# A change to a kernel

A Trainium2 kernel in raw Bass. Each change is traced through the code before it is run; then its result is given, and at the end why.

## The inputs

From the reference program:

~~~python
D_MODEL = 1024
BATCH = 1
SEQ = 128
DEPTH = 2
DEC_BATCH = 1
DEC_SEQ = 512
PAST_LEN = 128
GRID_W = 64
Q_BLOCK = 128
EPS = 1e-6
ROPE_THETA = 10000.0
N_MLA = (DEPTH + 1) // 2
N_GQA = DEPTH // 2
MLA_HEADS = 16
MLA_NOPE = 64
MLA_ROPE = 32
MLA_V = 64
Q_LORA = 384
KV_LORA = 256
KV_DIM = KV_LORA + MLA_ROPE
MLA_SCALE = 1.0 / math.sqrt(MLA_NOPE + MLA_ROPE)
GQA_HEADS = 16
GQA_KV_HEADS = 4
GQA_GROUP = GQA_HEADS // GQA_KV_HEADS
GQA_HEAD_DIM = 64
GQA_SCALE = 1.0 / math.sqrt(GQA_HEAD_DIM)
N_GROUPS = 4
EXPERTS_PER_GROUP = 4
N_EXPERTS = N_GROUPS * EXPERTS_PER_GROUP
TOP_K = 2
EXPERT_FF = 256
kernel_name = "hybrid_mla_gqa_hmoe_diffusion_step"
_drawn_inputs = setup_inputs
def setup_inputs(seed: int = 0) -> dict:
    key = jax.random.key(seed)
    ks = iter(jax.random.split(key, 40))
    f32 = jnp.float32
    D = D_MODEL
    def nrm(shape, scale):
        return scale * jax.random.normal(next(ks), shape, f32)
    def gain(shape):
        return 1.0 + 0.05 * jax.random.normal(next(ks), shape, f32)
    return {
        "x_prompt": nrm((BATCH, SEQ, D), 1.0),
        "x_sample": nrm((DEC_BATCH, DEC_SEQ, D), 1.0),
        "cache_mla": nrm((DEC_BATCH, N_MLA, PAST_LEN, KV_DIM), 1.0),
        "cache_gqa": nrm((DEC_BATCH, N_GQA, PAST_LEN, 2, GQA_KV_HEADS, GQA_HEAD_DIM), 1.0),
        "c": nrm((DEC_BATCH, D), 1.0),
        "c_ctx": nrm((D,), 1.0),
        "ada_w": nrm((DEPTH, D, 6 * D), 0.5 * D ** -0.5),
        "ada_b": nrm((DEPTH, 6 * D), 0.01),
        "norm_mix": gain((DEPTH, D)),
        "norm_ffn": gain((DEPTH, D)),
        "mla_w_dq": nrm((N_MLA, D, Q_LORA), D ** -0.5),
        "mla_q_norm": gain((N_MLA, Q_LORA)),
        "mla_w_uq": nrm((N_MLA, Q_LORA, MLA_HEADS * (MLA_NOPE + MLA_ROPE)), Q_LORA ** -0.5),
        "mla_w_dkv": nrm((N_MLA, D, KV_DIM), D ** -0.5),
        "mla_kv_norm": gain((N_MLA, KV_LORA)),
        "mla_w_uk": nrm((N_MLA, KV_LORA, MLA_HEADS, MLA_NOPE), KV_LORA ** -0.5),
        "mla_w_uv": nrm((N_MLA, KV_LORA, MLA_HEADS, MLA_V), KV_LORA ** -0.5),
        "mla_w_o": nrm((N_MLA, MLA_HEADS * MLA_V, D), (MLA_HEADS * MLA_V) ** -0.5),
        "gqa_w_qkv": nrm((N_GQA, D, (GQA_HEADS + 2 * GQA_KV_HEADS) * GQA_HEAD_DIM), D ** -0.5),
        "gqa_q_norm": gain((N_GQA, GQA_HEAD_DIM)),
        "gqa_k_norm": gain((N_GQA, GQA_HEAD_DIM)),
        "gqa_w_o": nrm((N_GQA, GQA_HEADS * GQA_HEAD_DIM, D), (GQA_HEADS * GQA_HEAD_DIM) ** -0.5),
        "moe_w_group": nrm((DEPTH, D, N_GROUPS), D ** -0.5),
        "moe_b_group": nrm((DEPTH, N_GROUPS), 0.01),
        "moe_w_expert": nrm((DEPTH, D, N_EXPERTS), D ** -0.5),
        "moe_b_expert": nrm((DEPTH, N_EXPERTS), 0.01),
        "moe_w_gate": nrm((DEPTH, N_EXPERTS, D, EXPERT_FF), D ** -0.5),
        "moe_w_up": nrm((DEPTH, N_EXPERTS, D, EXPERT_FF), D ** -0.5),
        "moe_w_down": nrm((DEPTH, N_EXPERTS, EXPERT_FF, D), EXPERT_FF ** -0.5),
        "final_norm": gain((D,)),
    }
def setup_inputs(seed=0):
    import zlib
    import numpy as np
    out = dict(_drawn_inputs(seed))
    spreads = {}
    factors = {'cache_mla': 4.451,
     'cache_gqa': 5.08,
     'ada_b': 3.662,
     'mla_q_norm': 8.0,
     'gqa_q_norm': 8.0,
     'moe_b_group': 5.744,
     'moe_b_expert': 8.0}
    for name, (base, spread) in spreads.items():
        noise = np.random.default_rng([zlib.crc32(name.encode()), seed]).standard_normal(out[name].shape)
        drawn = base * np.exp(spread * noise) if base else spread * noise
        out[name] = __import__('jax').numpy.asarray(drawn.astype(out[name].dtype))
    for name, factor in factors.items():
        out[name] = (out[name] * factor).astype(out[name].dtype)
    return out
~~~

## The kernel

This version passes the check below. Parts that the changes do not touch are left out, as marked.

~~~python
from contextlib import ExitStack
import numpy as np
import concourse.bass as bass
from concourse import mybir
F32 = mybir.dt.float32
I32 = mybir.dt.int32
ALU = mybir.AluOpType
ACT = mybir.ActivationFunctionType
AX = mybir.AxisListType
ds = bass.ds
P = 128
D = 1024
KD = D // P
NTILE = 5
# ... lines 15 to 25 left out
NG, EPG = 4, 4
NE = NG * EPG
NR = NG + NE
FF = 256
TOK = NTILE * P
PAIRS = 2 * TOK
SLOT_TILES = (PAIRS - NE) // P + NE
# ... lines 33 to 35 left out
NSLOT = 4
# ... lines 37 to 40 left out
ROUNDS = (SLOT_TILES - 2) // 2
LOOPED = 2 * ROUNDS
MASKED = -3.0e38
C_ID, C_ONE, C_TRI, C_CM = 0, P, 2 * P, 3 * P
C_SM = C_CM + LAT * ROPE
C_CG = C_SM + LAT * ROPE
C_SG = C_CG + LAT * HD
# ... lines 48 to 54 stand in the diff
    return ap.unsqueeze(1).broadcast_to([ap.shape[0], n, ap.shape[1]])
def blast(ap, n):
    return ap.unsqueeze(2).broadcast_to([ap.shape[0], ap.shape[1], n])
def split(ap, a):
# ... lines 59 to 65 left out
R_M = R_FREE + NTILE * (NG + NE + NG + NE + 2 * EPG + 4 + NG + 2 * EPG + 2 * NE)
MATRICES = (("dq", "dkv", "uk", "uv", "uq0", "uq1", "wo0", "wo1"), ("qkv0", "qkv1", "qkv2", "gwo0", "gwo1"))
def program(nc, ctx, A, O):
    def sb(name, cols, dt=F32):
        return ctx.enter_context(nc.sbuf_tensor(name, [P, cols], dt))
    def split_rows(ap):
        return ap.rearrange("p (a b) -> p a b", b=P)
    sems = {}
    def S(name, layer=None):
        key = name if layer is None else f"{name}_{layer}"
        if key not in sems:
            sems[key] = ctx.enter_context(nc.semaphore(key))
        return sems[key]
    const = sb("const", C_END)
    X = sb("X", NTILE * D)
    vecb, colb = sb("vecb", P), sb("colb", VB_END)
    cond = sb("cond", 2 * KD)
    modc = sb("modc", 2 * 96)
    modt = sb("modt", P)
    mod_vec = sb("mod_vec", 4 * P)
    gate_rows = sb("gate_rows", 2 * D)
    zeros = sb("zeros", P)
    kvn_row, qkn_row = sb("kvn_row", KVL), sb("qkn_row", 2 * HD)
    rbias, rw = sb("rbias", 2 * NR), sb("rw", KD * NR)
    ring = sb("ring", NSLOT * SLOT)
    ssq, rstd, st = sb("ssq", NTILE), sb("rstd", NTILE), sb("st", 2 * NTILE)
    hst, hsum, hinv = sb("hst", HEADS), sb("hsum", HEADS), sb("hinv", HEADS)
# ... lines 93 to 101 stand in the diff
    def bank(b, n=BANK, at=0):
        return ps[:, b * BANK + at:b * BANK + at + n]
    def ar(at, n):
        return arena[:, at:at + n]
    def xt(t):
        return X[:, ds(t * D, D)]
# ... lines 108 to 119 left out
    e_xs, e_xsT = ar(14000, 2 * D), ar(16048, 2 * D)
    e_sil, e_hid, e_hidT, e_y = ar(18096, 2 * FF), ar(18608, 2 * FF), ar(19120, 2 * FF), ar(19632, 2 * D)
    e_g = ar(4 * D, 4 * D)
# ... lines 123 to 136 left out
    place, uses, order = {}, [0] * NSLOT, []
    def item(name):
        s = len(order) % NSLOT
        uses[s] += 1
        place[name] = (s, 32 * uses[s], len(order))
        order.append(name)
    def use_of(n):
        kind, l, t = order[n]
        if kind in ("gu", "dn"):
            return S("gu_done" if kind == "gu" else "y_done", l), t + 1
        if kind == "ada":
            return S("ada_made"), ADA_ITEMS * l + t + 1
        return S("ring_used"), sum(x[0] not in ("gu", "dn", "ada") for x in order[:n + 1])
    for l in range(2):
# ... lines 151 to 157 left out
        for n in range(-len(order) % NSLOT):
            item(("pad", l, n))
        item(("gu", l, 0))
        for t in range(SLOT_TILES):
            if t + 1 < SLOT_TILES:
                item(("gu", l, t + 1))
            item(("dn", l, t))
        for n in range(-len(order) % NSLOT):
            item(("pad", 2 + l, n))
# ... lines 167 to 175 stand in the diff
        eng.drain().then_inc(S("phase_over"), 1)
        eng.wait_ge(S("phase_over"), 4 * (n + 1))
    rows_of = {"dq": A["mla_w_dq"][0], "dkv": A["mla_w_dkv"][0], "uk": A["mla_w_uk"], "uv": A["mla_w_uv"],
# ... lines 179 to 182 left out
    inputs = [(const[:], A["const"]), (mod_vec[0:MODS, :], A["vec_m"]), (vecb[0:VB_END, :], A["vec_b"]),
              (X[:, 0:D], A["x_prompt"][0]), (split(X[:, D:], LAT), A["x_sample"][0].rearrange("(t p) n -> p t n", p=P)),
# ... lines 185 to 188 left out
    for l in range(2):
        inputs.append((rbias[:, l * NR:l * NR + NG], A["moe_b_group"][l:l + 1, :].broadcast_to([P, NG])))
        inputs.append((rbias[:, l * NR + NG:(l + 1) * NR], A["moe_b_expert"][l:l + 1, :].broadcast_to([P, NE])))
    block = ctx.enter_context(nc.Block())
# ... lines 193 to 200 stand in the diff
            kk = src.shape[0] // P
            w = split(ring[:, s * SLOT:s * SLOT + kk * cols], kk)
            src = src.rearrange("(k p) n -> p k n", p=P)
            ha = (kk + 1) // 2
            sp.dma_start(w[:, 0:ha], src[:, 0:ha, off:off + cols]).then_inc(S(f"ring_landed{s}"), 16)
            sp.dma_start(w[:, ha:kk], src[:, ha:kk, off:off + cols]).then_inc(S(f"ring_landed{s}"), 16)
        def load_gu(l, t, e):
            s = place[("gu", l, t)][0]
            w = split(ring[:, s * SLOT:(s + 1) * SLOT], KD)
            for m, name in enumerate(("moe_w_gate", "moe_w_up")):
                src = A[name][l][ds(e, 1)].rearrange("e (k p) n -> p (e k) n", p=P)
                sp.dma_start(w[:, :, m * FF:(m + 1) * FF], src).then_inc(S(f"ring_landed{s}"), 16)
        def load_dn(l, t, e):
            s = place[("dn", l, t)][0]
            w = split(ring[:, s * SLOT:s * SLOT + 2 * D], 2)
            src = A["moe_w_down"][l][ds(e, 1)].rearrange("e (k p) n -> p (e k) n", p=P)
            for k in range(2):
                sp.dma_start(w[:, k:k + 1], src[:, k:k + 1]).then_inc(S(f"ring_landed{s}"), 16)
# ... lines 219 to 225 stand in the diff
            for name in order:
                if name[0] == "pad" and name[1] == l:
                    s, _, n = place[name]
                    free(n)
                    sp.nop().then_inc(S(f"ring_landed{s}"), 32)
        for l in range(2):
            for n in range(ADA_ITEMS) if l == 0 else range(ADA_SPLIT[1], ADA_ITEMS):
                load(("ada", l, n), A["ada_w"][l], BANK, n * BANK)
            for n in MATRICES[l]:
                load((n, l, 0), rows_of[n.rstrip("012")], *cols_of[n])
            if l == 0:
# ... lines 237 to 243 stand in the diff
            e = expert_of(0)
# ... lines 245 to 251 stand in the diff
                load_gu(l, u + 1, e_next)
# ... lines 253 to 270 stand in the diff
            dst = O[0][0] if t == 0 else O[1][0, (t - 1) * P:t * P, :]
            sp.dma_start(dst, e_h[:, t * D:(t + 1) * D]).then_inc(S("results_stored"), 16)
        sp.wait_ge(S("results_stored"), 16 * NTILE)
    @block.gpsimd
    def _(pool):
        pool.memset(zeros[:], 0.0).then_inc(S("zero_made"), 1)
# ... lines 277 to 283 stand in the diff
        nc.gpsimd.tensor_copy(split(m_kT[64:96, :], HEADS), bmid(m_krT[64:96, :], HEADS)).then_inc(S("rope_keys"), 1)
        for l in range(2):
            meet(pool, 2 * l)
            pool.wait_ge(S("routed", l), 1)
# ... lines 288 to 304 stand in the diff
    @block.scalar
    def _(act):
        for dst, src in inputs:
            act.dma_start(dst, src).then_inc(S("inputs"), 16)
        act.wait_ge(S("cols_ready"), 1)
        act.activation(cond[:], colb[:, VB_COND:VB_COND + 2 * KD], ACT.Silu).then_inc(S("cond_ready"), 1)
# ... lines 311 to 351 left out
        def experts(l):
# ... lines 353 to 358 left out
            act.dma_start(split(rw[:], KD)[:, :, 0:NG], A["moe_w_group"][l].rearrange("(k p) n -> p k n", p=P))\
                .then_inc(S("router_landed", l), 16)
            act.dma_start(split(rw[:], KD)[:, :, NG:NR], A["moe_w_expert"][l].rearrange("(k p) n -> p k n", p=P))\
# ... lines 362 to 371 left out
            act.activation(r_ex, r_sh, ACT.Exp).then_inc(S("r_exp", l), 1)
            if l == 0:
                mod_out(1, *ADA_SPLIT)
# ... lines 375 to 399 stand in the diff
        def turned_m(t):
            j = t if t > 0 else 5 if t == 0 else 0
            act.wait_ge(S("turned", 0), t + 2)
# ... lines 403 to 432 left out
        def ql(it):
            act.activation(split(qls, 3), split(m_qlT, 3)[:, :, ds(it * P, P)], ACT.Copy).then_inc(S("ql_ready"), 1)
# ... lines 435 to 444 left out
        with act.Fori(0, LAT - 1) as i:
# ... lines 446 to 486 left out
        def q_stage_g(it):
            act.activation(split(qT[:, 0:D], 8), split(g_qT, 8)[:, :, ds(it * P, P)], ACT.Copy).then_inc(S("q_ready", 1), 1)
# ... lines 489 to 492 left out
        with act.Fori(0, LAT - 1) as i:
# ... lines 494 to 502 left out
    def _(dve):
# ... lines 504 to 507 left out
        def modulation(l):
            dve.wait_ge(S("mod_landed", l), 16)
            m = modt[0:MODS, :]
            nc.vector.tensor_tensor(m, m, mod_vec[0:MODS, l * P:(l + 1) * P], ALU.add)
            settle()
            nc.vector.scalar_tensor_tensor(m, m, const[0:MODS, C_SEL:C_SEL + 1], mod_vec[0:MODS, (2 + l) * P:(3 + l) * P],
                                           ALU.add, ALU.mult).then_inc(S("mod_ready", l), 1)
# ... lines 515 to 517 left out
        def row_stats(name):
            dve.wait_ge(S(f"{name}_squared"), NTILE)
            nc.vector.tensor_scalar(st[:, 0:NTILE], ssq[:], 1.0 / D, EPS, ALU.mult, ALU.add).then_inc(S(f"{name}_mean"), 1)
# ... lines 521 to 523 left out
        def norm(l, t):
            if t >= 2:
                dve.wait_ge(S("n_turned", l), t - 1)
            nc.vector.tensor_scalar(xn[l](t), xt(t), rstd[:, t:t + 1], None, ALU.mult).then_inc(S("xn_ready", l), 1)
        def mod_cols(l, t):
# ... lines 529 to 532 left out
            for k in range(KD):
                at = 96 * l + 48 * v + k
                last = nc.vector.tensor_scalar(hT[l](t)[:, k * P:(k + 1) * P], ps[:, k * P:(k + 1) * P],
                                               modc[:, at + 8:at + 9], modc[:, at:at + 1], ALU.mult, ALU.add)
            last.then_inc(S("hT_ready", l), 1)
        def rope(out0, out1, cs, sn):
            nc.vector.tensor_tensor(out0, cs[..., 0], sn[..., 1], ALU.subtract)
            return nc.vector.tensor_tensor(out1, sn[..., 0], cs[..., 1], ALU.add)
        def residual(l, it, kind):
            dve.wait_ge(S("mixed"), tiles_before(l, it) + 1)
            mix = ps[:, 6 * BANK:8 * BANK]
            nc.vector.tensor_tensor(mix, mix, gate_rows[:, kind * D:(kind + 1) * D], ALU.mult)
            settle()
            nc.vector.tensor_tensor(xt(it), xt(it), mix, ALU.add).then_inc(S("mix_out"), 1)
        def heads(l, it, keys, last_mix=None):
            past = tiles_before(l, it)
            for h in range(HEADS + 2):
                if h == 2 and last_mix:
                    last_mix()
                if h < HEADS:
                    dve.wait_ge(S("scored"), past * HEADS + h + 1)
                    nc.vector.tensor_reduce(hst[:, h:h + 1], scores(h, keys), AX.XY, ALU.max, negate=True)\
                        .then_inc(S("max_ready"), 1)
                if 0 <= h - 1 < HEADS:
# ... lines 557 to 560 left out
                    nc.vector.tensor_scalar(pbuf(j, keys), pbuf(j, keys), hinv[:, j:j + 1], None, ALU.mult)\
# ... lines 562 to 571 left out
        def post_m(t):
            dve.wait_ge(S("proj_squared", 0), t + 1)
            nc.vector.tensor_scalar(pst[:, 2:3], pst[:, 0:1], 1.0 / QL, EPS, ALU.mult, ALU.add)
            nc.vector.tensor_scalar(pst[:, 3:4], pst[:, 1:2], 1.0 / KVL, EPS, ALU.mult, ALU.add).then_inc(S("proj_mean", 0), 1)
# ... lines 576 to 582 left out
            nc.vector.tensor_scalar(m_ql[:, (t % 2) * QL:(t % 2 + 1) * QL], bank(2, QL), pst[:, 6:7], None, ALU.mult)
            nc.vector.scalar_tensor_tensor(key[:, 0:KVL], bank(3, KVL), pst[:, 7:8], kvn_row[:], ALU.mult, ALU.mult)
# ... lines 585 to 587 left out
            else:
                cs, sn = m_rope[:, 0:ROPE], m_rope[:, ROPE:2 * ROPE]
                at = (t - 1) * ROPE
                nc.vector.tensor_tensor(cs, pe_, const[:, C_CM + at:C_CM + at + ROPE], ALU.mult)
                nc.vector.tensor_tensor(sn, pe_, const[:, C_SM + at:C_SM + at + ROPE], ALU.mult)
# ... lines 593 to 596 left out
        def post_g(t):
# ... lines 598 to 601 left out
            nc.vector.tensor_tensor(g_a, qk, qk, ALU.mult)
            settle()
            nc.vector.tensor_reduce(pst[:, 0:20], split(g_a, heads_), AX.X, ALU.add)
            settle()
            nc.vector.tensor_scalar(pst[:, 20:40], pst[:, 0:20], 1.0 / HD, EPS, ALU.mult, ALU.add).then_inc(S("proj_mean", 1), 1)
# ... lines 607 to 609 left out
            nc.vector.tensor_tensor(split(qk, heads_), split(qk, heads_), blast(pst[:, 0:20], HD), ALU.mult)
            settle()
            nc.vector.tensor_tensor(split(qk[:, 0:NQ], HEADS), split(qk[:, 0:NQ], HEADS), bmid(qkn_row[:, 0:HD], HEADS), ALU.mult)
            last = nc.vector.tensor_tensor(split(qk[:, NQ:W], KVH), split(qk[:, NQ:W], KVH), bmid(qkn_row[:, HD:2 * HD], KVH),
                                           ALU.mult)
            if t > 0:
                at = (t - 1) * HD
                settle()
                nc.vector.tensor_tensor(split(g_a, heads_), split(qk, heads_), bmid(const[:, C_CG + at:C_CG + at + HD], heads_), ALU.mult)
                nc.vector.tensor_tensor(split(g_b, heads_), split(qk, heads_), bmid(const[:, C_SG + at:C_SG + at + HD], heads_), ALU.mult)
# ... lines 620 to 644 left out
        def q_stage(it):
            if not isinstance(it, int) or it:
                dve.wait_ge(S("q_out"), it + 1)
                pe_ = split(q_tok, HEADS)[:, :, NOPE:QD]
                cos = const[:, ds(it * ROPE + (C_CM - ROPE), ROPE)]
                sin = const[:, ds(it * ROPE + (C_SM - ROPE), ROPE)]
                nc.vector.tensor_tensor(split(q_cos, HEADS), pe_, bmid(cos, HEADS), ALU.mult)
                nc.vector.tensor_tensor(split(q_sin, HEADS), pe_, bmid(sin, HEADS), ALU.mult)
# ... lines 653 to 659 left out
        def attend(l, stage):
# ... lines 661 to 664 left out
            with dve.Fori(1, LAT) as i:
# ... lines 666 to 670 left out
        def routing(l):
            r4 = const[:, C_R4:C_R4 + NG]
            n = [R_FREE]
            def new(cols):
                n[0] += cols
                return e_r[:, n[0] - cols:n[0]]
# ... lines 677 to 679 left out
            T5 = NTILE
            lg, le = new(T5 * NG), new(T5 * NE)
            sc4, t80, ein, e2 = new(T5 * NG), new(T5 * NE), new(T5 * EPG), new(T5 * EPG)
            gm, m1, m2, mx = new(T5), new(T5), new(T5), new(T5)
            og, o1, o2 = new(T5 * NG), new(T5 * EPG), new(T5 * EPG)
            M1, M2, M = new(T5 * NE), new(T5 * NE), new(T5 * NE)
# ... lines 686 to 693 stand in the diff
            lo = split(bank(2, T5 * 32), T5)
            nc.vector.tensor_tensor(split(lg, T5), lo[:, :, 0:NG], bmid(rbias[:, l * NR:l * NR + NG], T5), ALU.add)
            op(nc.vector.tensor_tensor(split(le, T5), lo[:, :, NG:NR], bmid(rbias[:, l * NR + NG:(l + 1) * NR], T5), ALU.add))
            def first_max(oh, v, m):
                op(nc.vector.tensor_reduce(m, split(v, T5), AX.X, ALU.max))
                op(nc.vector.tensor_tensor(split(sc4, T5), split(v, T5), blast(m, NG), ALU.is_equal))
                op(nc.vector.tensor_tensor(split(sc4, T5), split(sc4, T5), bmid(r4, T5), ALU.mult))
                op(nc.vector.tensor_reduce(mx, split(sc4, T5), AX.X, ALU.max))
                op(nc.vector.tensor_tensor(split(oh, T5), split(sc4, T5), blast(mx, NG), ALU.is_equal))
            first_max(og, lg, gm)
            nc.vector.tensor_tensor(split(sh[:, 0:T5 * NG], T5), split(lg, T5), blast(gm, NG), ALU.subtract)
            op(nc.vector.tensor_tensor(t80.rearrange("p (x j) -> p x j", j=EPG), le.rearrange("p (x j) -> p x j", j=EPG),
                                       blast(og, EPG), ALU.mult))
            op(nc.vector.tensor_reduce(split(ein, T5), t80.rearrange("p (t g j) -> p t j g", t=T5, g=NG), AX.X, ALU.add))
            first_max(o1, ein, m1)
            op(nc.vector.scalar_tensor_tensor(e2, o1, MASKED, ein, ALU.mult, ALU.add))
            first_max(o2, e2, m2)
            nc.vector.tensor_tensor(sh[:, T5 * NG:], m2, m1, ALU.subtract).then_inc(S("shifted", l), 1)
            for oh, m in ((o1, M1), (o2, M2)):
                for g in range(NG):
                    nc.vector.tensor_tensor(m.rearrange("p (t g j) -> p t g j", t=T5, g=NG)[:, :, g], split(oh, T5),
                                            blast(split(og, T5)[:, :, g], EPG), ALU.mult)
            settle()
            nc.vector.tensor_tensor(M, M1, M2, ALU.add).then_inc(S("picked", l), 1)
            dve.wait_ge(S("ranked", l), 1)
            op(nc.vector.tensor_copy(rank, bank(3, T5 * NE)))
            nc.vector.tensor_copy(cnt, bank(3, NE, T5 * NE))
            for t in range(1, T5):
                settle()
                nc.vector.tensor_tensor(rank[:, t * NE:(t + 1) * NE], rank[:, t * NE:(t + 1) * NE], cnt, ALU.add)
                settle()
                nc.vector.tensor_tensor(cnt, cnt, bank(3, NE, (T5 + t) * NE), ALU.add)
            settle()
            op(nc.vector.tensor_scalar(nt, cnt, 0.0, None, ALU.is_gt))
            for k in range(1, NTILE):
                op(nc.vector.scalar_tensor_tensor(nt, cnt, float(k * P), nt, ALU.is_gt, ALU.add))
            src = nt
            for k, dst in ((1, cs), (2, c2), (4, cs), (8, c2)):
                nc.vector.tensor_copy(dst[:, 0:k], src[:, 0:k])
                op(nc.vector.tensor_tensor(dst[:, k:NE], src[:, k:NE], src[:, 0:NE - k], ALU.add))
                src = dst
# ... lines 735 to 751 stand in the diff
            op(nc.vector.scalar_tensor_tensor(den, ex[:, T5 * NG:], 1.0, den, ALU.add, ALU.mult))
            op(nc.vector.reciprocal(w_pair[:, 0:T5], den))
            op(nc.vector.tensor_tensor(w_pair[:, T5:], w_pair[:, 0:T5], ex[:, T5 * NG:], ALU.mult))
        w_pair = e_r[:, R_W:R_W + 2 * NTILE]
        def experts(l):
            row_stats(f"ffn{l}")
            dve.wait_ge(S("rows_e", l), 16 * 6)
            for t in range(NTILE):
                v = 0 if t == 0 else 1
                h = e_h[:, t * D:(t + 1) * D]
                nc.vector.scalar_tensor_tensor(h, xt(t), rstd[:, t:t + 1], e_row[:, 2 * v * D:(2 * v + 1) * D], ALU.mult, ALU.mult)
                settle()
                nc.vector.tensor_tensor(h, h, e_row[:, (2 * v + 1) * D:(2 * v + 2) * D], ALU.add).then_inc(S("h_ready", l), 1)
            routing(l)
            def xsT(t, u):
                dve.wait_ge(S("xs_used", l), t + 1)
                nc.vector.tensor_copy(e_xsT[:, (u % 2) * D:(u % 2 + 1) * D], ps[:, 0:D]).then_inc(S("xsT_ready", l), 1)
            def hid(t, u):
                dve.wait_ge(S("sil_ready", l), t + 1)
                c = slice((u % 2) * FF, (u % 2 + 1) * FF)
                nc.vector.tensor_tensor(e_hid[:, c], bank(2 + u % 2, FF, FF), e_sil[:, c], ALU.mult).then_inc(S("hid_ready", l), 1)
            def hidT(t, u):
                dve.wait_ge(S("hid_turned", l), t + 1)
                nc.vector.tensor_copy(e_hidT[:, (u % 2) * FF:(u % 2 + 1) * FF], bank(4, FF)).then_inc(S("hidT_ready", l), 1)
# ... lines 776 to 792 stand in the diff
                v = 0 if t == 0 else 1
                nc.vector.tensor_scalar(a, a, w_pair[:, t:t + 1], None, ALU.mult)
                settle()
                nc.vector.scalar_tensor_tensor(a, b, w_pair[:, NTILE + t:NTILE + t + 1], a, ALU.mult, ALU.add)
                settle()
                nc.vector.tensor_tensor(a, a, gate_rows[:, v * D:(v + 1) * D], ALU.mult)
                settle()
                nc.vector.tensor_tensor(xt(t), xt(t), a, ALU.add).then_inc(S("combined", l), 1)
# ... lines 801 to 812 left out
        for t in range(NTILE):
            nc.vector.scalar_tensor_tensor(e_h[:, t * D:(t + 1) * D], xt(t), rstd[:, t:t + 1], e_row[:, 0:D], ALU.mult, ALU.mult)\
                .then_inc(S("y_ready"), 1)
    @block.tensor
    def _(pe):
        mm = nc.tensor.matmul
        def turn(out, in_, rows=P):
            return nc.tensor.transpose(out, in_, ident[0:rows, 0:rows])
        pe.wait_ge(S("inputs"), 16 * len(inputs))
        turn(bank(7, VB_END), vecb[0:VB_END, :], VB_END).then_inc(S("cols_turned"), 1)
        def ada(l, a, b):
            c = cond[:].rearrange("p (v k) -> p k v", v=2)
            for n in range(a, b):
# ... lines 826 to 828 left out
                w = split(slot_of(("ada", l, n), SLOT), KD)
                for k in range(KD):
                    last = mm(bank(4 + n % 2)[0:2, :], c[:, k], w[:, k], start=k == 0, stop=k == KD - 1)
                last.then_inc(S("ada_made"), 1)
        def turn_mods(l):
            pe.wait_ge(S("mod_ready", l), 1)
            turn(bank(6, MODS), modt[0:MODS, :], MODS).then_inc(S("mod_turned", l), 1)
        def turn_tile(l, t):
# ... lines 837 to 839 left out
            for k in range(KD):
                last = turn(ps[:, k * P:(k + 1) * P], xn[l](t)[:, k * P:(k + 1) * P])
            last.then_inc(S("n_turned", l), 1)
        def project(l, t, parts, out_sem):
# ... lines 844 to 846 left out
            for b, (name, cols) in enumerate(parts):
                if t == 0:
                    wait_landed(pe, (name, l, 0))
                w = split(slot_of((name, l, 0), KD * cols), KD)
                for k in range(KD):
                    last = mm(bank(2 + b, cols), hT[l](t)[:, k * P:(k + 1) * P], w[:, k], start=k == 0, stop=k == KD - 1)
            last.then_inc(S("projected", l), 1)
        def mix(l, it, half):
            name = (MATRICES[l][-2 + half], l, 0)
            w = split(slot_of(name, SLOT), KD)
            for k in range(KD):
                last = mm(bank(6 + half), oT[:, k * P:(k + 1) * P], w[:, k], start=k == 0, stop=k == KD - 1)
            if half:
                last.then_inc(S("mixed"), 1)
        def heads(l, it, keys, score_of, v_of, last_mix=None):
# ... lines 862 to 865 left out
            for n in range(HEADS + 3):
# ... lines 867 to 876 left out
                if 0 <= n - 2 < HEADS:
# ... lines 878 to 881 left out
                    for j in range(keys // P):
                        last = turn(ps[:, 4 * BANK + j * P:4 * BANK + (j + 1) * P], pbuf(h, keys)[:, j * P:(j + 1) * P])
# ... lines 884 to 893 left out
        def attend(l, make_q, turn_q, score_of, v_of):
            def tile(it, keys, last, more):
                heads(l, it, keys, score_of, v_of, last)
                if more:
# ... lines 898 to 900 left out
                if more:
# ... lines 902 to 908 left out
            with pe.Fori(1, LAT - 1) as i:
# ... lines 910 to 917 left out
        def turn_keys_m(t):
            j = t if t > 0 else 5 if t == 0 else 0
            if t >= 0:
                pe.wait_ge(S("proj_out", 0), t + 1)
                pe.wait_ge(S("turned_out", 0), t + 1)
                for m in range(3):
                    turn(bank(4, P, m * P), m_ql[:, (t % 2) * QL + m * P:(t % 2) * QL + (m + 1) * P])
            key = m_key[:, j * KV:(j + 1) * KV]
            for m in range(2):
                turn(bank(5, P, m * P), key[:, m * P:(m + 1) * P])
            turn(ps[0:ROPE, 5 * BANK + 2 * P:5 * BANK + 3 * P], key[:, KVL:KV]).then_inc(S("turned", 0), 1)
        def turn_keys_g(t):
            W = NQ + NK
            if t >= 0:
                pe.wait_ge(S("qk_ready"), t + 1)
                pe.wait_ge(S("turned_out", 1), t + 1)
                for m in range(8):
                    turn(ps[:, 5 * BANK + m * P:5 * BANK + (m + 1) * P], g_qk[:, (t % 2) * W + m * P:(t % 2) * W + (m + 1) * P])
# ... lines 936 to 939 left out
            for h in range(KVH):
                last = turn(ps[0:HD, 7 * BANK + h * P:7 * BANK + (h + 1) * P], k[:, h * HD:(h + 1) * HD])
# ... lines 942 to 995 left out
        def turn_q(it):
# ... lines 997 to 999 left out
            for h in range(HEADS):
                last = turn(ps[0:QD, h * P:(h + 1) * P], q_tok[:, h * QD:(h + 1) * QD])
# ... lines 1002 to 1007 left out
        def pads(l):
            n = sum(x[0] == "pad" and x[1] == l for x in order)
            if n:
                used(n)
        def experts(l):
            def turn_h(t):
# ... lines 1014 to 1016 left out
                for k in range(KD):
                    last = turn(ps[:, k * P:(k + 1) * P], e_h[:, t * D + k * P:t * D + (k + 1) * P])
# ... lines 1019 to 1021 left out
            for t in range(NTILE):
# ... lines 1023 to 1025 left out
                for k in range(KD):
                    last = mm(bank(2, NR, t * 32), e_hT[:, (t % 2) * D + k * P:(t % 2) * D + (k + 1) * P], rw[:, k * NR:(k + 1) * NR],
                              start=k == 0, stop=k == KD - 1)
# ... lines 1029 to 1031 left out
            pe.wait_ge(S("picked", l), 1)
            M = e_r[:, R_M:R_M + NTILE * NE]
            mm(bank(3, NTILE * NE), tri, M, start=True, stop=True)
            mm(bank(3, NTILE * NE, NTILE * NE), ones, M, start=True, stop=True).then_inc(S("ranked", l), 1)
# ... lines 1036 to 1050 stand in the diff
                              start=k == 0, stop=k == KD - 1)
                last.then_inc(S("gu_done", l), 1)
            def turn_hid(t, u):
                pe.wait_ge(S("hid_ready", l), t + 1)
# ... lines 1055 to 1064 stand in the diff
                        last = mm(bank(6 + n), e_hidT[:, (u % 2) * FF + k * P:(u % 2) * FF + (k + 1) * P],
                                  w[:, k, n * BANK:(n + 1) * BANK], start=k == 0, stop=k == 1)
                last.then_inc(S("y_done", l), 1)
            turn_rows(0, 0, 0)
# ... lines 1069 to 1086 stand in the diff
        turn_mods(1)
        meet(pe, 1)
        projection(1, (("qkv0", BANK), ("qkv1", BANK), ("qkv2", BANK)), turn_keys_g, S("qk_ready"))
        pe.wait_ge(S("turned_out", 1), NKEYT)
# ... lines 1091 to 1101 left out
def constants():
    c = np.zeros((P, C_END), np.float32)
    c[:, C_ID:C_ID + P] = np.eye(P)
    c[:, C_ONE:C_ONE + P] = 1.0
    c[:, C_TRI:C_TRI + P] = np.triu(np.ones((P, P)), 1)
    t = np.arange(LAT * P)
    row, col = (t // GRID_W).astype(np.float32), (t % GRID_W).astype(np.float32)
    for dim, at_c, at_s in ((ROPE, C_CM, C_SM), (HD, C_CG, C_SG)):
        axis = dim // 2
        inv = np.power(np.float32(10000.0), -np.arange(0, axis, 2, dtype=np.float32) / np.float32(axis)).astype(np.float32)
        ang = np.concatenate([row[:, None] * inv, col[:, None] * inv], axis=1)
        for f, at in ((np.cos, at_c), (np.sin, at_s)):
            v = np.repeat(f(ang).astype(np.float32), 2, axis=1).reshape(LAT, P, dim)
# ... lines 1115 to 1120 stand in the diff
    import concourse.bacc as bacc
    from concourse.bass_utils import run_bass_kernel_spmd
    a = {n: np.ascontiguousarray(np.asarray(x)) for n, x in inputs.items()}
    small = ("c", "c_ctx", "ada_b", "norm_mix", "norm_ffn", "mla_q_norm")
    lay = {n: x for n, x in a.items() if n not in small}
    one = np.ones((KD, P), np.float32)
    bias = [np.concatenate([a["ada_b"][l].reshape(-1, P)] * 2) for l in range(2)]
    gain = [np.concatenate([one, a["norm_mix"][l].reshape(KD, P), one, one, a["norm_ffn"][l].reshape(KD, P), one] * 2)
            for l in range(2)]
    lay["vec_m"] = np.ascontiguousarray(np.concatenate(bias + gain, axis=1))
    lay["vec_b"] = np.concatenate([a["c_ctx"].reshape(-1, P), a["c"].reshape(-1, P), a["mla_q_norm"].reshape(-1, P)])
    lay["mla_w_uk"] = a["mla_w_uk"].reshape(KVL, HEADS * NOPE)
    lay["mla_w_uv"] = a["mla_w_uv"].reshape(KVL, HEADS * VD)
    lay["const"] = constants()
    nc = bacc.Bacc("TRN2", target_bir_lowering=False, num_devices=1)
    A = {n: nc.dram_tensor(f"in_{n}", x.shape, mybir.dt.from_np(x.dtype), kind="ExternalInput").ap() for n, x in lay.items()}
    shapes = ((1, P, D), (1, LAT * P, D), (1, 1, P, KV), (1, 1, P, 2, KVH, HD))
    O = [nc.dram_tensor(f"out_{i}", s, F32, kind="ExternalOutput").ap() for i, s in enumerate(shapes)]
# ... lines 1139 to 1142 left out
~~~

## The check

Each version is built for the chip and then run in the instruction-level simulator with its race detector on. The run must end, and the outputs must be finite and agree with the reference within bounds. A version can fail by a data race, a semaphore race, a deadlock, NaN or inf, wrong values, a read of memory that it has not written, or a refusal by the build. The simulator fills memory that was never written with NaN and refuses most reads of bytes that still belong to an earlier tile.

## Change 1, to the kernel above

~~~diff
--- before.py
+++ after.py
@@ -48,7 +48,8 @@
 C_R4 = C_SG + LAT * HD
 C_TI = C_R4 + NG
 C_SEL = C_TI + SLOT_TILES
-C_END = C_SEL + 1
+C_RND = C_SEL + 1
+C_END = C_RND + ROUNDS
 MODS = 2 * 6 * KD
 VB_COND, VB_QN, VB_END = 0, 16, 19
 def bmid(ap, n):
@@ -93,9 +94,9 @@
     pst = sb("pst", 3 * (HEADS + KVH))
     arena = sb("arena", ARENA)
     expert, slot_i = sb("expert", SLOT_TILES, I32), sb("slot_i", 2 * NTILE, I32)
+    rounds = sb("rounds", 2, I32)
     ps = ctx.enter_context(nc.psum_tensor("ps", [P, 8 * BANK], F32))
-    hs = nc.dram_tensor("slot_rows", (SLOT_TILES * P, D), F32).ap()
-    ys = nc.dram_tensor("slot_out", (SLOT_TILES * P, D), F32).ap()
+    slots = nc.dram_tensor("slot_rows", (SLOT_TILES * P, D), F32).ap()
     modraw = [nc.dram_tensor(f"mod_raw{l}", (2, 6 * D), F32).ap() for l in range(2)]
     modrow = [nc.dram_tensor(f"mod_rows{l}", (2, 6, D), F32).ap() for l in range(2)]
     ident, ones, tri = const[:, C_ID:C_ID + P], const[:, C_ONE:C_ONE + P], const[:, C_TRI:C_TRI + P]
@@ -167,9 +168,12 @@
     def slot_of(name, cols):
         s = place[name][0]
         return ring[:, s * SLOT:s * SLOT + cols]
-    def wait_landed(pe, name, more=0):
+    def wait_landed(pe, name, more=0, less=0):
         s, v, _ = place[name]
-        pe.wait_ge(S(f"ring_landed{s}"), more + v)
+        pe.wait_ge(S(f"ring_landed{s}"), more + (v - less))
+    def rounds_needed(eng, l):
+        eng.wait_ge(S("routed", l), 1)
+        return eng.value_load(rounds[0:1, 0:1], min_val=1, max_val=ROUNDS)
     def tiles_before(l, it):
         return it + NTILE * l
     def meet(eng, n):
@@ -193,8 +197,17 @@
     @block.sync
     def _(sp):
         def free(n):
-            if n >= NSLOT:
+            if n >= NSLOT and not (order[n - NSLOT][0] in ("gu", "dn") and order[n][0] not in ("gu", "dn")):
                 sp.wait_ge(*use_of(n - NSLOT))
+        def fill_slots(l, R):
+            last = place[("dn", l, SLOT_TILES - 1)][2]
+            for n in range(last - NSLOT + 1, last + 1):
+                kind, _, t = order[n]
+                sp.wait_ge(S("gu_done" if kind == "gu" else "y_done", l), R * 2 + (t - LOOPED + 1))
+                sp.nop().then_inc(S("slots_used"), 1)
+                with sp.Fori(0, ROUNDS) as i:
+                    with sp.If(i >= R):
+                        sp.nop().then_inc(S(f"ring_landed{n % NSLOT}"), 32)
         def load(name, src, cols, off):
             s, _, n = place[name]
             free(n)
@@ -219,7 +232,7 @@
         def load_rows(l, t, u, used=None):
             if used is not None:
                 sp.wait_ge(S("xs_used", l), used)
-            sp.dma_start(e_xs[:, (u % 2) * D:(u % 2 + 1) * D], hs[ds(t * P, P), :]).then_inc(S(f"xs_landed{u % 2}", l), 16)
+            sp.dma_start(e_xs[:, (u % 2) * D:(u % 2 + 1) * D], slots[ds(t * P, P), :]).then_inc(S(f"xs_landed{u % 2}", l), 16)
         def expert_of(t):
             return sp.value_load(expert[0:1, ds(t, 1)], min_val=0, max_val=NE - 1)
         def pads(l):
@@ -237,7 +250,7 @@
                 for n in range(ADA_SPLIT[1]):
                     load(("ada", 1, n), A["ada_w"][1], BANK, n * BANK)
             pads(l)
-            sp.wait_ge(S("routed", l), 1)
+            R = rounds_needed(sp, l)
             sp.wait_ge(S("rows_scattered", l), 16 * 2 * NTILE)
             load_rows(l, 0, 0)
             load_rows(l, 1, 1)
@@ -245,7 +258,7 @@
             if l == 0:
                 sp.wait_ge(S("ada_made"), ADA_ITEMS + ADA_SPLIT[1])
             load_gu(l, 0, e)
-            def turn(t, u):
+            def turn(t, u, before=None):
                 e, e_next = expert_of(t), expert_of(t + 1)
                 if u:
                     sp.wait_ge(S("gu_done", l), t)
@@ -253,18 +266,21 @@
                 if u + 2 < SLOT_TILES:
                     load_rows(l, t + 2, u, t + 1)
                 if u >= 2:
-                    sp.wait_ge(S("y_done", l), t - 1)
+                    sp.wait_ge(S("y_done", l), t - 1 if before is None else before)
                 load_dn(l, u, e)
             for t in range(2):
                 turn(t, t)
             with sp.Fori(1, ROUNDS) as i:
-                for u in range(2):
-                    turn(i * 2 + u, u + 2)
+                with sp.If(i < R):
+                    for u in range(2):
+                        turn(i * 2 + u, u + 2)
+            before = sp.value_load(rounds[0:1, 1:2], min_val=1, max_val=LOOPED - 1)
             for t in range(LOOPED, SLOT_TILES - 1):
-                turn(t, t)
-            e = expert_of(SLOT_TILES - 1)
-            sp.wait_ge(S("y_done", l), SLOT_TILES - 2)
+                turn(R * 2 + (t - LOOPED), t, before if t == LOOPED else R * 2 + (t - LOOPED - 1))
+            e = expert_of(R * 2 + (SLOT_TILES - 1 - LOOPED))
+            sp.wait_ge(S("y_done", l), R * 2 + (SLOT_TILES - 2 - LOOPED))
             load_dn(l, SLOT_TILES - 1, e)
+            fill_slots(l, R)
             pads(2 + l)
         for t in range(NTILE):
             sp.wait_ge(S("y_ready"), t + 1)
@@ -277,7 +293,7 @@
         pool.wait_ge(S("zero_made"), 1)
         pool.wait_ge(S("ada_made"), ADA_ITEMS)
         for t in range(SLOT_TILES):
-            pool.dma_start(split_rows(hs[t * P:(t + 1) * P, :]), bmid(zeros[:], KD)).then_inc(S("table_zeroed"), 16)
+            pool.dma_start(split_rows(slots[t * P:(t + 1) * P, :]), bmid(zeros[:], KD)).then_inc(S("table_zeroed"), 16)
         pool.wait_ge(S("table_zeroed"), 16 * SLOT_TILES)
         pool.wait_ge(S("turned_out", 0), NKEYT)
         pool.wait_ge(S("state_stored", 0), 16)
@@ -288,17 +304,16 @@
             for t in range(NTILE):
                 for c in range(2):
                     pool.indirect_dma_start(
-                        hs, bass.IndirectOffsetOnAxis(ap=slot_i[:, 2 * t + c:2 * t + c + 1], axis=0),
+                        slots, bass.IndirectOffsetOnAxis(ap=slot_i[:, 2 * t + c:2 * t + c + 1], axis=0),
                         e_h[:, t * D:(t + 1) * D], None).then_inc(S("rows_scattered", l), 16)
             pool.wait_ge(S("rows_scattered", l), 16 * 2 * NTILE)
-            pool.wait_ge(S("y_stored0", l), 16 * ((SLOT_TILES + 1) // 2 + 1))
-            pool.wait_ge(S("y_stored1", l), 16 * (SLOT_TILES // 2 + 1))
+            pool.wait_ge(S("last_stored"), 32 * (l + 1))
             for t in range(NTILE):
                 if t >= 2:
                     pool.wait_ge(S("combined", l), t - 1)
                 for c in range(2):
                     pool.indirect_dma_start(
-                        e_g[:, (2 * (t % 2) + c) * D:(2 * (t % 2) + c + 1) * D], None, ys,
+                        e_g[:, (2 * (t % 2) + c) * D:(2 * (t % 2) + c + 1) * D], None, slots,
                         bass.IndirectOffsetOnAxis(ap=slot_i[:, 2 * t + c:2 * t + c + 1], axis=0))\
                         .then_inc(S(f"gathered{t % 2}", l), 16)
             meet(pool, 2 * l + 1)
@@ -375,25 +390,28 @@
             def sil(t, u):
                 act.wait_ge(S("gu_done", l), t + 1)
                 act.activation(e_sil[:, (u % 2) * FF:(u % 2 + 1) * FF], bank(2 + u % 2, FF), ACT.Silu).then_inc(S("sil_ready", l), 1)
-            def y_out(t, u, r):
+            def y_out(t, u, r, last=False):
                 act.wait_ge(S("y_done", l), t + 1)
                 act.wait_ge(S(f"y_stored{u % 2}", l), r * 16 + 16)
                 y = e_y[:, (u % 2) * D:(u % 2 + 1) * D]
                 act.activation(y, ps[:, 6 * BANK:8 * BANK], ACT.Copy).then_inc(S("y_out", l), 1)
                 act.wait_ge(S("y_out", l), t + 2)
-                act.dma_start(ys[ds(t * P, P), :], y).then_inc(S(f"y_stored{u % 2}", l), 16)
+                stored = S("last_stored") if last else S(f"y_stored{u % 2}", l)
+                act.dma_start(slots[ds(t * P, P), :], y).then_inc(stored, 16)
             act.drain().then_inc(S("y_out", l), 1)
             for b in range(2):
                 act.drain().then_inc(S(f"y_stored{b}", l), 16)
+            R = rounds_needed(act, l)
             sil(0, 0)
             with act.Fori(0, ROUNDS) as i:
-                for u in range(2):
-                    sil(i * 2 + (u + 1), u + 1)
-                    y_out(i * 2 + u, u, i)
-            for t in range(LOOPED, SLOT_TILES):
-                if t + 1 < SLOT_TILES:
-                    sil(t + 1, t + 1)
-                y_out(t, t, t // 2)
+                with act.If(i < R):
+                    for u in range(2):
+                        sil(i * 2 + (u + 1), u + 1)
+                        y_out(i * 2 + u, u, i)
+            for k in range(SLOT_TILES - LOOPED):
+                if k + 1 < SLOT_TILES - LOOPED:
+                    sil(R * 2 + (k + 1), k + 1)
+                y_out(R * 2 + k, k, R + k // 2, k >= SLOT_TILES - LOOPED - 2)
         r_sh, r_ex = e_r[:, R_SH:R_SH + NTILE * (NG + 1)], e_r[:, R_EX:R_EX + NTILE * (NG + 1)]
         act.wait_ge(S("inputs"), 16 * len(inputs))
         squares("mix0", m_junk)
@@ -686,8 +704,9 @@
             den, gw = new(T5), new(T5)
             cnt, nt, cs, c2 = new(NE), new(NE), new(NE), new(NE)
             te, te1 = new(SLOT_TILES * NE), new(SLOT_TILES)
-            slots = new(2 * T5)
+            place_ = new(2 * T5)
             rank = new(T5 * NE)
+            need, rnd = new(ROUNDS), new(1)
             assert n[0] <= 1600, n[0]
             sh, ex = e_r[:, R_SH:R_SH + T5 * (NG + 1)], e_r[:, R_EX:R_EX + T5 * (NG + 1)]
             dve.wait_ge(S("logits", l), T5)
@@ -735,17 +754,21 @@
             nc.vector.tensor_tensor(split(te, SLOT_TILES), blast(const[:, C_TI:C_TI + SLOT_TILES], NE), bmid(c2, SLOT_TILES),
                                     ALU.is_ge)
             op(nc.vector.tensor_tensor(cs, c2, nt, ALU.subtract))
+            nc.vector.tensor_scalar(need, const[:, C_RND:C_RND + ROUNDS], c2[:, NE - 1:NE], None, ALU.is_lt)
             nc.vector.tensor_reduce(te1, split(te, SLOT_TILES), AX.X, ALU.add)
             op(nc.vector.tensor_scalar(cs, cs, float(P), None, ALU.mult))
             op(nc.vector.tensor_tensor(split(t80, T5), split(rank, T5), bmid(cs, T5), ALU.add))
             op(nc.vector.tensor_tensor(M1, M1, t80, ALU.mult))
             nc.vector.tensor_tensor(M2, M2, t80, ALU.mult)
-            sl = slots.rearrange("p (t c) -> p c t", c=2)
+            sl = place_.rearrange("p (t c) -> p c t", c=2)
             settle()
             nc.vector.tensor_reduce(sl[:, 0], split(M1, T5), AX.X, ALU.add)
             nc.vector.tensor_reduce(sl[:, 1], split(M2, T5), AX.X, ALU.add)
+            nc.vector.tensor_reduce(rnd, need, AX.X, ALU.add)
             op(nc.vector.tensor_scalar(te1, te1, float(NE - 1), None, ALU.min))
-            nc.vector.tensor_copy(slot_i[:], slots)
+            nc.vector.tensor_copy(slot_i[:], place_)
+            nc.vector.tensor_copy(rounds[:, 0:1], rnd)
+            nc.vector.tensor_scalar(rounds[:, 1:2], rnd, 2.0, -1.0, ALU.mult, ALU.add)
             nc.vector.tensor_copy(expert[:], te1).then_inc(S("routed", l), 1)
             dve.wait_ge(S("r_exp", l), 1)
             op(nc.vector.tensor_reduce(den, split(ex[:, 0:T5 * NG], T5), AX.X, ALU.add))
@@ -776,17 +799,19 @@
             xsT(0, 0)
             hid(0, 0)
             xsT(1, 1)
+            R = rounds_needed(dve, l)
             with dve.Fori(0, ROUNDS) as i:
-                for u in range(2):
-                    hidT(i * 2 + u, u)
-                    xsT(i * 2 + (u + 2), u)
-                    hid(i * 2 + (u + 1), u + 1)
-            for t in range(LOOPED, SLOT_TILES):
-                hidT(t, t)
-                if t + 2 < SLOT_TILES:
-                    xsT(t + 2, t)
-                if t + 1 < SLOT_TILES:
-                    hid(t + 1, t + 1)
+                with dve.If(i < R):
+                    for u in range(2):
+                        hidT(i * 2 + u, u)
+                        xsT(i * 2 + (u + 2), u)
+                        hid(i * 2 + (u + 1), u + 1)
+            for k in range(SLOT_TILES - LOOPED):
+                hidT(R * 2 + k, k)
+                if k + 2 < SLOT_TILES - LOOPED:
+                    xsT(R * 2 + (k + 2), k)
+                if k + 1 < SLOT_TILES - LOOPED:
+                    hid(R * 2 + (k + 1), k + 1)
             for t in range(NTILE):
                 dve.wait_ge(S(f"gathered{t % 2}", l), 32 * (t // 2 + 1))
                 a, b = (e_g[:, (2 * (t % 2) + c) * D:(2 * (t % 2) + c + 1) * D] for c in range(2))
@@ -1036,15 +1061,15 @@
             if l == 0:
                 ada(1, *ADA_SPLIT)
                 pads(0)
-            pe.wait_ge(S("routed", l), 1)
+            R = rounds_needed(pe, l)
             def turn_rows(t, u, r):
                 pe.wait_ge(S(f"xs_landed{u % 2}", l), r * 16 + 16)
                 for k in range(KD):
                     last = turn(ps[:, k * P:(k + 1) * P], e_xs[:, (u % 2) * D + k * P:(u % 2) * D + (k + 1) * P])
                 last.then_inc(S("xs_used", l), 1)
-            def gate_up(t, u, more=0):
+            def gate_up(t, u, more=0, less=0):
                 pe.wait_ge(S("xsT_ready", l), t + 1)
-                wait_landed(pe, ("gu", l, u), more)
+                wait_landed(pe, ("gu", l, u), more, less)
                 w = split(slot_of(("gu", l, u), SLOT), KD)
                 for k in range(KD):
                     last = mm(bank(2 + u % 2), e_xsT[:, (u % 2) * D + k * P:(u % 2) * D + (k + 1) * P], w[:, k],
@@ -1055,10 +1080,10 @@
                 for k in range(2):
                     last = turn(bank(4, P, k * P), e_hid[:, (u % 2) * FF + k * P:(u % 2) * FF + (k + 1) * P])
                 last.then_inc(S("hid_turned", l), 1)
-            def down(t, u, more=0):
+            def down(t, u, more=0, less=0):
                 pe.wait_ge(S("hidT_ready", l), t + 1)
                 pe.wait_ge(S("y_out", l), t + 1)
-                wait_landed(pe, ("dn", l, u), more)
+                wait_landed(pe, ("dn", l, u), more, less)
                 w = split(slot_of(("dn", l, u), 2 * D), 2)
                 for n in range(2):
                     for k in range(2):
@@ -1069,18 +1094,20 @@
             gate_up(0, 0)
             turn_rows(1, 1, 0)
             with pe.Fori(0, ROUNDS) as i:
-                for u in range(2):
-                    turn_hid(i * 2 + u, u)
-                    gate_up(i * 2 + (u + 1), u + 1, i * 32)
-                    turn_rows(i * 2 + (u + 2), u, i + 1)
-                    down(i * 2 + u, u, i * 32)
-            for t in range(LOOPED, SLOT_TILES):
-                turn_hid(t, t)
-                if t + 1 < SLOT_TILES:
-                    gate_up(t + 1, t + 1)
-                if t + 2 < SLOT_TILES:
-                    turn_rows(t + 2, t, t // 2 + 1)
-                down(t, t)
+                with pe.If(i < R):
+                    for u in range(2):
+                        turn_hid(i * 2 + u, u)
+                        gate_up(i * 2 + (u + 1), u + 1, i * 32)
+                        turn_rows(i * 2 + (u + 2), u, i + 1)
+                        down(i * 2 + u, u, i * 32)
+            for u in range(LOOPED, SLOT_TILES):
+                k = u - LOOPED
+                turn_hid(R * 2 + k, u)
+                if u + 1 < SLOT_TILES:
+                    gate_up(R * 2 + (k + 1), u + 1, R * 32, ROUNDS * 32)
+                if u + 2 < SLOT_TILES:
+                    turn_rows(R * 2 + (k + 2), u, R + (k // 2 + 1))
+                down(R * 2 + k, u, R * 32, ROUNDS * 32)
         experts(0)
         pads(2)
         ada(1, ADA_SPLIT[1], ADA_ITEMS)
@@ -1115,6 +1142,7 @@
             c[:, at:at + LAT * dim] = v.transpose(1, 0, 2).reshape(P, LAT * dim)
     c[:, C_R4:C_R4 + NG] = NG - np.arange(NG)
     c[:, C_TI:C_TI + SLOT_TILES] = np.arange(SLOT_TILES)
+    c[:, C_RND:C_RND + ROUNDS] = SLOT_TILES - LOOPED + 2 * np.arange(ROUNDS)
     c[0:MODS, C_SEL] = [(r // KD) % 6 in (1, 4) for r in range(MODS)]
     return c
 def kernel(**inputs):
~~~

### Trace

1. The diff in order.
   - Constants: `C_RND`, with `C_END` grown by `ROUNDS` columns.
   - SBUF: `rounds`, [P, 2] int32.
   - DRAM: `hs` and `ys` become one `slots`.
   - `wait_landed` gains `less`. `rounds_needed` waits `routed` and loads `rounds[0,0]`.
   - sync: `free` drops waits where a non-expert item follows an expert item. New `fill_slots` touches `slots_used` and `ring_landed0..3`. The loop body goes under `If(i < R)`. The tail is indexed by `R * 2 + k`, with `before`.
   - gpsimd: scatters to and gathers from `slots`, and waits on `last_stored`.
   - scalar: loop under `If`, tail by k, and the last two stores signal `last_stored`.
   - vector: routing computes `need`, `rnd` and `rounds`. Loop under `If`, tail by k.
   - tensor: the same, with `R * 32` and `ROUNDS * 32` in landed waits.
   - host: fills `C_RND`.

2. Sizes. PAIRS = 2*640 = 1280. SLOT_TILES = 1264//128 + 16 = 25. ROUNDS = 23//2 = 11 and LOOPED = 22, so the tail is 3 tiles. The constants are 3, 5, ..., 23. `need` is 1 where const < total, with total = `c2[:, 15]`, the inclusive prefix sum of tile counts. Total lies in 10..25.
   - Total 10: 3, 5, 7, 9 give R = 4, and 2*4+3 = 11 tiles cover 10.
   - Total 18: 3..17 give R = 8, 19 tiles.
   - Total 25: R = 11, 25 tiles.

   No used tile is skipped, and `min_val=1, max_val=ROUNDS` holds.

3. Are `need` and `rnd` read after they settle? `c2` is settled by the `op` of the k=8 step and again by `op(... cs, c2, nt ...)`. `need` is followed by several `op` calls and a `settle()` before `tensor_reduce(rnd, need, ...)`. Then `op(... te1 ... min)` stands before `tensor_copy(rounds[:, 0:1], rnd)`. The second column reads `rnd`, not `rounds`, and gives 2R-1. Both writes precede `tensor_copy(expert[:], te1).then_inc(S("routed", l), 1)` on Vector, whose queue the Trainium skill (PSUM page) calls strict FIFO. It also says that the next op does not start until the pipe empties, but that this drain is no visibility fence for a dependent read. Are the two `rounds` writes complete at `routed`? Both precede the incrementing copy, with a different output, and the increment fires on that copy's completion. `rounds[:, 0:1]` has another instruction between. `rounds[:, 1:2]` is directly ahead, and its reader is another engine after the semaphore. A one-column write ahead of a 25-column copy in one in-order pipe lands first.

4. Operands. The pointer scalar `c2[:, NE-1:NE]` is fp32 [P,1]. All inputs are SBUF from partition 0, so no quadrant mismatch arises. R up to 11 and 2R-1 up to 21 convert exactly to int32.

5. Scratch. The visible `new` sizes sum to 1149 up to `rank`; `need, rnd` adds 12. They come after `M`, so `R_M` does not move. R_FREE is not printed, but 1161 leaves 439 below 1600. SBUF grows by 44 + 8 bytes; ARENA is not printed, so no total can be formed.

6. sync loads, R = 8. `turn(0)` and `turn(1)` load rows 2 and 3. Trips i = 1..7 run t = 2..15 and load rows up to 17. The tail `turn(16, 22, before=15)` loads row 18, gate/up as `("gu",l,23)` and down as 22. `turn(17, 23, 16)` loads gu 24 and dn 23. The last waits `y_done` at R*2+1 = 17, which is t-1 for t = 18. Original waits were t-1 as well. For R = 1, `before` = 1 and `turn(2, 22)` waits y_done 1, matching t-1. The greatest row end is (24+1)*128 = 3200, in bounds.

7. Ring positions. Relative to a base that is a multiple of 4: gu0 at 0, gu_t at 2t-1, dn_t at 2t+2, except dn24 at 49. gu23 sits at 45, slot 1, use base+12. Less ROUNDS*32 it gives base+1 uses, the value of gu1; adding R*32 gives R further uses. sync has put exactly R+1 expert loads in slot 1 by then (gu1, gu3, ..., the 2R+1 one). gu24 at 47 is slot 3: base+12-11+R, and sync has loaded tiles 2, 4, ..., 2R+2, which is R+1. dn22 at 46, slot 2: use 12, so R+1; loads dn0, dn2, ..., dn2R are R+1. dn23 at 48, slot 0: use 13, so R+2; gu0 plus dn1, ..., dn(2R+1) are R+2. dn24 at 49, slot 1: use 13, so R+2. All agree. dn24 overwrites gu(2R+1) after y_done 2R+1, and `gate_up` of tile 2R+1 stands before `down` of tile 2R in the tensor tail.

8. Does the later ring accounting stay absolute? `fill_slots` covers n = 46..49: dn22, gu24, dn23, dn24, with waits y_done 2R+1, gu_done 2R+3, y_done 2R+2, y_done 2R+3. Then (11-R)*32 goes to each of the four slots, restoring `v` for everything after. Can a nop increment meet a tensor wait early? The last expert wait on slot 2 is dn22, passed at y_done 2R+1; slot 3 is gu24, passed at gu_done 2R+3; slot 0 is dn23; slot 1 is dn24. Every increment follows the last expert wait on its slot. Later waits need the whole sum, including the next load, which sync issues after the nops. With 11-R = 0 nothing is added.

9. Dropped waits in `free`. 50 items leave two pads at 50 and 51, whose n-4 are 46 and 47. The next items, 52 and 53, have n-4 = 48 and 49. Exactly these four are skipped, and `fill_slots` has waited for all four on the same queue. From 54 on, n-4 is a pad and the `ring_used` wait remains. `load_gu` and `load_dn` never called `free`.

10. Rows landed and used. The tensor tail k=0 calls `turn_rows(2R+2, 22, R+1)`, which waits xs_landed0 at 16(R+2). Loads of tiles 0, 2, ..., 2R+2 are R+2. Vector: the loop ends with xsT(2R+1) and hid(2R); the tail does hidT 2R, xsT 2R+2, hid 2R+1, then hidT, hid 2R+2, then hidT. Scalar: sil to 2R in the loop, then 2R+1 and 2R+2. Parities of 22, 23, 24 equal those of k = 0, 1, 2, so banks 2/3 and the e_xs, e_sil, e_hid and e_y halves match.

11. Is every store complete before the gather? DMA completion is not FIFO per the Trainium skill (DMA page), so the waits ahead of the last two stores are counted too. y_stored1 starts at 16; k=1 waits R*16+16, which is the drain plus all R odd stores. k=2 waits (R+1)*16+16, the drain plus R even stores plus k=0. Both last stores are thus issued after all earlier ones have landed, and the gather waits `32 * (l + 1)`, the full count of both. In layer 1 the count starts at 32 and ends at 64.

12. Does sharing `slots` overwrite input rows? The store of tile t needs y_done t+1, which rests on hid, gate_up, xsT, `turn_rows` and xs_landed of tile t. The concurrent load is of t+1 or later, in other rows. Two dynamic stores of different tiles were already in flight together before. The first loads wait `rows_scattered` at 160. Layer 1 scatters come after layer 0 gathers: Vector waits `gathered`, then gpsimd passes `meet`. Padding rows in layer 1 hold layer 0's finite outputs, are independent per row, and are never gathered. Layer 0 rows are zeroed first.

13. Is `rounds` rewritten while still read? Scalar, tensor and Vector read it before their meets. sync reads `before` after its loop, then issues loads on whose landing tensor waits (dn of the tail) before any later phase. Vector's layer 1 routing lies behind that.

14. New wait of scalar on `routed`. Its `r_exp` increment is earlier in its stream, and Vector raises `routed` before waiting `r_exp`. Tensor's `ada(1, ...)` precedes its own routed wait, as scalar's `mod_out` precedes this one. No cycle closes. The two new semaphores add 2 to a count that cannot be formed here. Whether the builder accepts `If(i < R)` between two registers on each engine, or register loads on tensor, the Trainium skill does not say.

15. Weighing. No fault follows from the printed lines. The riskiest new access is the gather from `slots` after only `last_stored`. It is closed by `act.wait_ge(S(f"y_stored{u % 2}", l), r * 16 + 16)` ahead of both last stores. The next riskiest, the ring count, is closed by `fill_slots`. The forecast is a pass, with residual doubt on the control-flow forms and the race detector's view of the nop increments.

Verdict before the run: it passes the check (chance of passing: 81 in 100).

### Result

The version passed the check.

## Why change 1 passed

A near version failed with a data race:

~~~text
RaceCondition: Single-core race (core 0)
WRITE(ring) without proper synchronization with prior op WRITE(ring) that updates ring_landed1 to 496, but this WRITE only waited on ring_landed1 >= 480. Both are SDMA packets (numbered per (queue, engine) ring, over the whole run, in the order their producers registered them): prior is packets on HWDGE queue of SP (qSPDynamicHW) engines 0,1,2,3,4,5,6,7,8,9,10,11,12,13,14,15 (#135 on engine 0); current is packets on HWDGE queue of SP (qSPDynamicHW) engines 0,1,2,3,4,5,6,7,8,9,10,11,12,13,14,15 (#139 on engine 0): same ring (engine 0), but no packet from #135 up to (not including) #139 carries  [cut]
[cut]
~~~

From that version to this one (the hunks that bear on the fault; 13 others are left out):

~~~diff
--- before.py
+++ after.py
@@ -170,7 +169,7 @@
         s = place[name][0]
         return ring[:, s * SLOT:s * SLOT + cols]
-    def wait_landed(pe, name, more=0):
+    def wait_landed(pe, name, more=0, less=0):
         s, v, _ = place[name]
-        pe.wait_ge(S(f"ring_landed{s}"), more + v)
+        pe.wait_ge(S(f"ring_landed{s}"), more + (v - less))
     def rounds_needed(eng, l):
         eng.wait_ge(S("routed", l), 1)
@@ -1082,8 +1081,8 @@
                     last = turn(bank(4, P, k * P), e_hid[:, (u % 2) * FF + k * P:(u % 2) * FF + (k + 1) * P])
                 last.then_inc(S("hid_turned", l), 1)
-            def down(t, u, more=0):
+            def down(t, u, more=0, less=0):
                 pe.wait_ge(S("hidT_ready", l), t + 1)
                 pe.wait_ge(S("y_out", l), t + 1)
-                wait_landed(pe, ("dn", l, u), more)
+                wait_landed(pe, ("dn", l, u), more, less)
                 w = split(slot_of(("dn", l, u), 2 * D), 2)
                 for n in range(2):
@@ -1102,11 +1101,12 @@
                         turn_rows(i * 2 + (u + 2), u, i + 1)
                         down(i * 2 + u, u, i * 32)
-            for k in range(SLOT_TILES - LOOPED):
-                turn_hid(R * 2 + k, k)
-                if k + 1 < SLOT_TILES - LOOPED:
-                    gate_up(R * 2 + (k + 1), k + 1, R * 32)
-                if k + 2 < SLOT_TILES - LOOPED:
-                    turn_rows(R * 2 + (k + 2), k, R + (k // 2 + 1))
-                down(R * 2 + k, k, R * 32)
+            for u in range(LOOPED, SLOT_TILES):
+                k = u - LOOPED
+                turn_hid(R * 2 + k, u)
+                if u + 1 < SLOT_TILES:
+                    gate_up(R * 2 + (k + 1), u + 1, R * 32, ROUNDS * 32)
+                if u + 2 < SLOT_TILES:
+                    turn_rows(R * 2 + (k + 2), u, R + (k // 2 + 1))
+                down(R * 2 + k, u, R * 32, ROUNDS * 32)
         experts(0)
         pads(2)
~~~

The place most easily broken is the shortened tail's ring naming. Tile 24 has no next `gu`, so `("dn", l, 24)` sits at offset 49, slot 1; `("dn", l, 2)` is at offset 6, slot 2. `down(R * 2 + k, u, R * 32, ROUNDS * 32)` keeps the real name (u = 24) and `more + (v - less)` corrects the count: base+13-11+R = base+R+2 uses, exactly slot 1's loads.

The near version called `down(R * 2 + k, k, R * 32)`. Tail names 1 and 2 for `gu`, 0 and 1 for `dn`, have the same slots and totals as 23, 24, 22 and 23. Only the last `down` differs: it waited on and read slot 2, so nothing on tensor waited for dn24's landing on slot 1. Its `y_done` then proved only 480 (15 × 32). dn24's first half raises `ring_landed1` to 496, and the next slot-1 load, offset 53, was ordered after 480 only. #135 and #139 likely are dn24's first half and item 53's first half; the message names no lines. The near kernel would also have multiplied by slot 2's weights (not run to a comparison).

The deciding rule, from the message and the DMA page: for two writes of the same bytes, ring order gives no completion order; a wait that proves the first complete, such as one for its full semaphore count, must come before the second.

On a chip. No chip run of this version is shown, and a pass in the simulator leaves that open.

The trace in hindsight. The forecast was right. Step 7 decided it: it placed dn24 at 49, slot 1, and matched the wait with R+2 loads; step 8 closed the later sum.

Step 9 is false in "From 54 on, n-4 is a pad": only 54 and 55 have pads (50 and 51) behind them; 56 has item 52. Its closure of the four dropped waits stands.

Step 11 is false in "Both last stores are thus issued after all earlier ones have landed": the k=1 store waits only `y_stored1`, so the even store of k=0 may still be in flight when it is issued. Only the k=2 store comes after every store up to k=0 has landed. The conclusion stands, because the gather waits for the full count of both last stores, and the k=2 store is issued only after the waits on both `y_stored` semaphores.

Step 3's "lands first" is inference from the queue order, not a stated rule for independent writes. Steps 5 and 14 left ARENA, R_FREE and the semaphore total open. The pass settles, for this build and simulator, the space, the `If(i < R)` form and the tensor register load, and the detector's view of the nop increments.

To carry over. When a fixed tail of a rotating buffer is re-indexed after a variable loop, compute slot and count of each tail item under both names, the last one especially where the item pattern ends early, and check that some engine waits for each load's full count and that the engine which issues the next write of the slot is ordered after that wait.
